# A change to a kernel

A Trainium2 kernel in Tile. Each change is traced through the code before it is run; then its result is given, and at the end why.

## The inputs

From the reference program:

~~~python
D_MODEL = 1024
BATCH = 1
SEQ = 512
DEPTH = 1
DEC_BATCH = 8
DEC_SEQ = 1
PAST_LEN = 2048
PAGE_SIZE = 128
HEAD_DIM = 64
ROPE_DIM = HEAD_DIM // 4
ROPE_THETA = 500000.0
DSWA_GROUPS = ((128, 1), (512, 4), (2048, 16))
HEADS_PER_GROUP = 4
N_GROUPS = len(DSWA_GROUPS)
A_HEADS = N_GROUPS * HEADS_PER_GROUP
A_QKV = A_HEADS * HEAD_DIM
A_OUT = HEADS_PER_GROUP * HEAD_DIM
BAND = 128
M_HEADS = 4
M_INNER = D_MODEL
M_DK = M_INNER // M_HEADS
M_DV = M_INNER // M_HEADS
CONV_W = 4
M_CHUNK = 64
D_FF = -(-(8 * D_MODEL) // (3 * 256)) * 256
PLE_DIM = 256
EPS = 1e-6
NEG = -1e30
OFF_AQ = 0
OFF_AK = OFF_AQ + A_QKV
OFF_AV = OFF_AK + A_QKV
OFF_MQ = OFF_AV + A_QKV
OFF_MK = OFF_MQ + M_INNER
OFF_MV = OFF_MK + M_INNER
OFF_MO = OFF_MV + M_INNER
OFF_MI = OFF_MO + M_INNER
OFF_MF = OFF_MI + M_HEADS
OFF_GA = OFF_MF + M_HEADS
OFF_GB = OFF_GA + D_MODEL
IN_COLS = OFF_GB + D_MODEL
kernel_name = 'dilated_swa_mlstm_hybrid_step'
~~~

The reference program's inputs, by name, type and shape:

~~~text
x_prompt: float32 [1, 512, 1024]
x_sample: float32 [8, 1, 1024]
cache_kv_w128: float32 [1, 8, 128, 2, 4, 64]
cache_kv_w512: float32 [1, 8, 512, 2, 4, 64]
cache_kv_w2048: float32 [1, 8, 2048, 2, 4, 64]
state_conv: float32 [1, 8, 3, 2048]
state_C: float32 [1, 8, 4, 256, 256]
state_n: float32 [1, 8, 4, 256]
state_m: float32 [1, 8, 4]
p_prompt: float32 [1, 1, 512, 256]
p_sample: float32 [1, 8, 1, 256]
norm_mix: float32 [1, 1024]
w_in: float32 [1, 1024, 8456]
conv_w: float32 [1, 4, 2048]
conv_b: float32 [1, 2048]
b_igate: float32 [1, 4]
b_fgate: float32 [1, 4]
mh_norm: float32 [1, 4, 256]
w_proj_a: float32 [1, 256, 1024]
w_proj_b: float32 [1, 1024, 1024]
w_out: float32 [1, 1024, 1024]
norm_ffn: float32 [1, 1024]
w_gate: float32 [1, 1024, 2816]
w_up: float32 [1, 1024, 2816]
w_down: float32 [1, 2816, 1024]
norm_ple: float32 [1, 1024]
w_ple_gate: float32 [1, 1024, 1024]
w_ple_proj: float32 [1, 256, 1024]
norm_final: float32 [1024]
~~~

## The kernel

This version passes the check below. Parts that the changes do not touch are left out, as marked.

~~~python
from contextlib import ExitStack
import numpy as np
import concourse.bass as bass
from concourse import mybir
F32 = mybir.dt.float32
F32R = mybir.dt.float32r
AF = mybir.ActivationFunctionType
ALU = mybir.AluOpType
AX = mybir.AxisListType
PSUM = bass.MemoryType.PSUM
DRAM = bass.MemoryType.DRAM
TP, TS = 512, 8
T = TP + TS
TH = T // 2
KD = 8
# ... lines 16 to 23 left out
def kernel_body(tc, a):
    nc = tc.nc
    with ExitStack() as ctx:
        const = ctx.enter_context(tc.tile_pool(name="const", bufs=1))
        sb = ctx.enter_context(tc.tile_pool(name="sb", bufs=1))
        psp = ctx.enter_context(tc.tile_pool(name="psp", bufs=1, space=PSUM))
# ... lines 30 to 42 stand in the diff
    def new(self, tile, tag, bufs):
        i = self.count.get(tag, 0)
        self.count[tag] = i + 1
        self.slot[tile.tensor.name] = (tag, i % bufs)
        return tile
    def cost(self, eng, op, out, aps, args):
        n = max(x.free_size() for x in aps)
        if eng == "pe":
            n = out.free_size()
            if op == "transpose":
                return max(256, 2 * n) / 2400.0
            return (max(256, n) if aps[1].dtype == F32R else max(512, 4 * n)) / 2400.0 + 0.006
        psum = any(x.space == PSUM for x in aps)
        ones = sum(x.free_size() == 1 for x in aps)
        if eng == "act":
            c = (0.06 if psum else 0.1) + n * 0.000834 + 0.093 * ones
            fn = args[2] if op == "activation" else None
            if fn in (AF.Sqrt, AF.Silu, AF.Exp, AF.Tanh):
                s = AF.Exp if fn == AF.Tanh else fn
                if s != self.table:
                    c += 1.3
                self.table = s
            return c
        if eng == "dve":
            if op == "reciprocal":
                return 0.07 + n * 0.0064
            fast = op in ("tensor_copy", "tensor_scalar", "memset") and not psum
            return 0.06 + 0.06 * ones + n * (0.00052 if fast else 0.00104)
        per = dict(tensor_tensor=0.0021, tensor_scalar=0.0037,
                   tensor_copy=0.0035, memset=0.001)
        return 0.08 + n * per[op]
    def last(self, d, k, eng):
        return max((t for e, t in d.get(k, {}).items() if e != eng), default=0.0)
    def start(self, eng, outs, ins):
        s = self.t[eng]
        for x in ins:
            s = max(s, self.last(self.wr, self.key(x), eng))
        for x in outs:
            k = self.key(x)
            s = max(s, self.last(self.wr, k, eng), self.last(self.rd, k, eng))
        return s
    def mark(self, eng, outs, ins, end):
        for x in ins:
            self.rd.setdefault(self.key(x), {})[eng] = end
        for x in outs:
            self.wr.setdefault(self.key(x), {})[eng] = end
    def emit(self, eng, op, args, kw):
        aps = [x for x in list(args) + list(kw.values()) if hasattr(x, "tensor")]
        outs = [aps[0]]
        if "accum_out" in kw:
            outs.append(kw["accum_out"])
        if op == "tensor_tensor_reduce":
            outs.append(args[-1])
        s = self.start(eng, outs, aps[1:])
        if op == "dma_start":
            self.t["sp"] = s + 0.06
            self.t["hw"] = max(self.t["hw"], s) + 0.45
# ... lines 100 to 106 stand in the diff
        return self.last(self.wr, self.key(x), None)
    def idle(self, tag, i, bufs):
        k = (tag, i % bufs)
        return max(self.last(self.wr, k, None), self.last(self.rd, k, None))
class Engine:
    def __init__(self, ck, name, e):
        self.ck, self.name, self.e = ck, name, e
    def __getattr__(self, op):
        fn = getattr(self.e, op)
        def call(*args, **kw):
            fn(*args, **kw)
            self.ck.emit(self.name, op, args, kw)
        return call
def _body(nc, a, const, sb, psp, drp):
    ck = Clock()
    V, S_, G_, PE, SP = (Engine(ck, n, e) for n, e in (
        ("dve", nc.vector), ("act", nc.scalar), ("pool", nc.gpsimd), ("pe", nc.tensor), ("sp", nc.sync)))
    NB = dict(raw=3, hi=3, lo=3, S=5, X=16, G=21, WK=4, OB=8, z=3, sw=1, zc=2, yc=2, y=4,
              P1=2, P2=2, cm=2, on=4, W0=2, W1=2, W2=2, W3=2, hm=2, sm=4, sm48=4,
              pp=2, b1=4)
    WIDTH = dict(W1=384, W2=256, W3=128, raw=512, hi=512, lo=512, zc=ZC, yc=ZC - 3)
    used = dict.fromkeys(("pp", "G", "WK", "b1", "z", "y", "zc", "yc", "S", "P1", "P2", "cm", "hm"), 0)
    def tl(tag, name, shape=None, dt=F32):
        w = WIDTH.get(tag, 520)
        if tag in used:
            used[tag] += 1
        return ck.new(sb.tile(list(shape or (128, w)), dt, name=name, tag=tag, bufs=NB[tag]), tag, NB[tag])
    def small(n, name):
        return tl("sm" if n <= 4 else "sm48", name, (128, n))
    def pair():
        used["pp"] += 1
        return ck.new(psp.tile([128, 2, 512], F32, name="pp", tag="pp", bufs=2), "pp", 2)
    def bank(shape=(128, 512)):
        used["b1"] += 1
        return ck.new(psp.tile(list(shape), F32, name="b1", tag="b1", bufs=4), "b1", 4)
    def f(x):
        return x.bitcast(F32)
    def p2(x):
        return x.rearrange("p (a b) -> p a b", a=2)
    def free(n, tag):
        used[tag] -= n
    SIDE, LIM, SLACK, THIN, BIAS, EVLIM = (PAR[k] for k in ("SIDE", "LIM", "SLACK", "THIN", "BIAS", "EVLIM"))
    def on(engs, *tiles, lim=None, **rooms):
# ... lines 150 to 156 stand in the diff
                i = ck.count.get(tag, 0)
                if any(ck.idle(tag, i + j, NB[tag]) > now + SLACK for j in range(n)):
                    return False
            if engs[0] == "pe":
                if ck.side > SIDE:
                    return False
                t = now
            else:
                t = min(ck.t[e] for e in engs)
                if t > now + (LIM if lim is None else lim):
                    return False
# ... lines 168 to 175 stand in the diff
        def spawn(self, gen, first=False):
            (self.evs if first else self.live).append([None, gen])
        def run(self):
            for q in (self.evs, self.live):
                for p in list(q):
                    while p[0] is None or p[0]():
                        try:
                            p[0] = next(p[1])
# ... lines 184 to 186 left out
    pr = Procs()
    idle = [0]
    def stall():
        t = ck.t["pe"]
        ck.side = 0.0
        feed()
        pr.run()
        if ck.t["pe"] == t:
# ... lines 195 to 213 stand in the diff
            SP.dma_start(dst, src)
            if then:
                then()
        pr.spawn(g())
    def pick(names, op, out, ins):
        def end(n):
            table, ck.table = ck.table, ck.table
            return ck.start(n, [out], ins) + ck.cost(n, op, out, [out] + ins, ()) + (BIAS if n == "dve" else 0.0)
        return min(names, key=end)
    ENG = dict(act=S_, dve=V, pool=G_)
    def copy(dst, src, names=("act", "dve")):
        n = pick(names, "tensor_copy", dst, [src])
        if n == "act":
            S_.copy(dst, src)
        else:
            ENG[n].tensor_copy(dst, src)
# ... lines 230 to 240 left out
    def square(dst, x):
        n = pick(("act", "pool"), "tensor_tensor", dst, [x])
        if n == "act":
            S_.activation(dst, x, AF.Square)
        else:
            G_.tensor_tensor(dst, x, x, op=ALU.mult)
    def split(hi, lo, src, scale=None):
        if scale is None:
            copy(hi, src)
            sub(lo, src, f(hi))
            return
        if pick(("act", "dve"), "tensor_scalar", hi, [src]) == "act":
            S_.activation(hi, src, AF.Copy, scale=scale)
        else:
            V.tensor_scalar(hi, src, scale, None, op0=ALU.mult)
        stt(lo, src, scale, f(hi), ALU.mult, ALU.subtract)
    def hl(src, tag, name, scale=None, w=520):
        hi = tl(tag, name + "h", (128, w), F32R)
        lo = tl(tag, name + "l", (128, w), F32R)
        split(hi, lo, src, scale)
        return hi, lo
    jobs, order = [], []
    order_pos = [0]
    copies = []
    for g, w in enumerate(WINS):
        for b in range(8):
            for r0 in range(0, w - 1, 256):
                copies.append((g, b, r0, min(w - 1, r0 + 256)))
    copies.reverse()
    def cache_copy():
# ... lines 271 to 278 stand in the diff
        return j
    def group(js):
        n = max(len(j["chunks"]) for j in js)
        for c in range(n):
            order.extend((j, c) for j in js if c < len(j["chunks"]))
    split_at, dma_at = [0], [0]
    raws, parts, kept = {}, {}, {}
    def dma_chunk():
        c = dma_at[0]
        j, ci = order[c]
        src, _, n = j["chunks"][ci]
        dma_at[0] += 1
        if j["keep"] and (j["keep"], ci) in kept:
            return
        if j["keep"]:
            kept[j["keep"], ci] = None
        raw = tl("raw", "raw", (128, 4, 128))
        SP.dma_start(raw[:, :n, :j["M"]], src)
        raws[c] = raw
    def split_chunk():
        c = split_at[0]
        j, ci = order[c]
        n, M, key = j["chunks"][ci][2], j["M"], j["keep"]
        split_at[0] += 1
        if c not in raws:
            parts[c] = kept[key, ci]
            return
        raw = raws.pop(c)[:, :n, :M]
        hi = tl(next(keeptags) if key else "hi", "whi", (128, 4, 128), F32R)
        lo = tl(next(keeptags) if key else "lo", "wlo", (128, 4, 128), F32R)
        split(hi[:, :n, :M], lo[:, :n, :M], raw)
        parts[c] = hi, lo
        if key:
            kept[key, ci] = hi, lo
    def feed(force=False):
# ... lines 314 to 320 stand in the diff
            dma_chunk()
    def have(r, k):
        return k in r if isinstance(r, dict) else k < len(r)
    def dense_to(end):
        for c in range(order_pos[0], end):
            order_pos[0] = c
            feed()
            j, ci = order[c]
            if j["i"] == 0:
                while used["pp"] >= 2:
# ... lines 331 to 333 left out
            src, k0, n = j["chunks"][ci]
            hi, lo = parts.pop(c)
            M, ps = j["M"], j["ps"]
            for kk in range(n):
# ... lines 338 to 340 left out
                pr.run()
                while not have(j["r"], k0 + kk):
                    stall()
                xh, xl = j["r"][k0 + kk]
                while max(ck.ready(x) for x in (hi, lo, xh, xl)) > ck.t["pe"]:
                    stall()
                s = ck.side
                for q, (w_, x_) in enumerate(((hi, xh), (hi, xl), (lo, xh))):
                    if q == 2:
                        feed()
                        pr.run()
                    for h in j["halves"]:
                        PE.matmul(ps[:M, h, :TH], w_[:, kk, :M], x_[:, h * TH:h * TH + TH],
# ... lines 354 to 361 stand in the diff
    def std(name, m):
        return [(a[name][m, hf], 4 * hf, 4) for hf in range(2)]
    xT = a["xT"]
    par = const.tile([128, 152], F32, name="par")
    gmix, gffn, gple, gfin = (par[:, 8 * i:8 * i + 8] for i in range(4))
    cw = par[:, 32:112].rearrange("p (m j) -> p m j", j=5)
# ... lines 368 to 373 left out
    eps_t = const.tile([128, 1], F32, name="eps_t")
# ... lines 375 to 378 left out
    flag = {}
    HS = [slice(h * TH, h * TH + TH) for h in range(2)]
    def norm(sq, name):
        yield on("pe", sq, b1=2)
        bk = [bank() for _ in range(2)]
        for h in range(2):
            PE.matmul(bk[h][:, :TH], ones, sq[:, HS[h]], start=True, stop=True)
        for h in range(2):
            S_.activation(rb[:, HS[h]], bk[h][:, :TH], AF.Sqrt, scale=1.0 / 1024, bias=eps_t)
# ... lines 388 to 390 left out
        flag[name] = True
# ... lines 392 to 396 left out
    def rows4(name, n=520):
        return tl("G", name, (4, n))
    drow = drp.tile([3, 4, 512], F32, name="drow")
    d24 = drp.tile([4, 24], F32, name="d24")
    s24b = const.tile([128, 4, 24], F32, name="s24b")
    ucol = const.tile([128, 4, 4], F32, name="ucol")
    def ev_gates(ps):
        yield on("act dve", ps, G=1)
# ... lines 405 to 411 stand in the diff
        ig = gt[0:4]
        lf, fz, ab, ez, nz = (rows4(n) for n in ("lf", "fz", "ab", "ez", "nz"))
        bcs, uu, cm, mt, wkr = (rows4(n) for n in ("bcs", "uu", "cm", "mt", "wkr"))
        bcs, uu, cm, wkr = (t[:, :TP] for t in (bcs, uu, cm, wkr))
        V.tensor_copy(fz, gt[32:36])
# ... lines 417 to 419 left out
        S_.activation(ez, ab, AF.Exp, scale=-1.0)
# ... lines 421 to 444 left out
        V.tensor_tensor_scan(cm, uu, uu, 0.0, op0=ALU.max, op1=ALU.max)
        yield on("dve")
        V.tensor_tensor(mt[:, :TP], bcs, cm, op=ALU.add)
        ncl = const.tile([4, 1], F32, name="ncl")
        V.tensor_scalar(ncl, cm[:, 511:512], -1.0, None, op0=ALU.mult)
# ... lines 450 to 456 left out
        S_.activation(wkr, uu, AF.Exp, bias=ncl)
        S_.activation(s24[:, 0:8], lfm, AF.Exp)
        S_.activation(s24[:, 8:16], s24[:, 8:16], AF.Exp)
        S_.activation(s24[:, 16:24], mt[:, TP:], AF.Exp, scale=-1.0)
# ... lines 461 to 468 left out
        SP.dma_start(drow[0], cm)
# ... lines 470 to 474 left out
        free(11, "G")
# ... lines 476 to 478 left out
        flag["rows"] = True
    def ev_rope(kind, g, i):
        def gen(ps):
            yield on("dve", rope, ps, lim=EVLIM, z=1)
            z = tl("z", "z")
            sw = tl("sw", "sw")
            V.stream_shuffle(p2(sw), ps, SW)
            V.tensor_tensor(p2(z), ps, p2(rC), op=ALU.mult)
            free(1, "pp")
            yield on("dve pool", sw)
            mul(sw, sw, rS)
            yield on("dve pool", sw, z)
            add(z, z, sw)
            yield on("act dve", z, G=2)
            hi, lo = (tl("G", "qk"[kind] + x, (128, TP), F32R) for x in "hl")
            if g == 0:
                split(hi, lo, z[:, :TP])
            else:
                split(*(t.rearrange("p (r j) -> p r j", r=4) for t in (hi, lo)),
# ... lines 498 to 505 left out
    def ev_va(g, i):
        def gen(ps):
            yield on("act dve", ps, lim=EVLIM, z=1)
# ... lines 509 to 514 left out
            yield on("pe", z, cst, b1=1, G=1)
            v = tl("G", "v", (128, 4, 128))
# ... lines 517 to 532 left out
    def load_wkb(h):
        yield lambda: "rows" in flag
# ... lines 535 to 537 left out
    def ev_conv(h, w, dt):
        m = 8 * w + 2 * h + dt
        def gen(ps):
            if w == 0 and dt == 1:
                pr.spawn(load_wkb(h))
            yield on("act dve", ps, lim=EVLIM, zc=1, yc=1)
            zc = tl("zc", "zc")
            y = tl("yc", "yc")
            zs = zc[:, ZO:ZC].rearrange("p (b j) -> p b j", j=4)
            copy(p2(zc[:, 3:523]), ps)
            free(1, "pp")
            G_.memset(zc[:, 0:3], 0.0)
            G_.tensor_copy(zs[:, :, 0:3], cst_s[:, m])
            G_.tensor_copy(zs[:, :, 3], zc[:, TP + 3:TP + 11])
            yield on("act", zc)
            S_.activation(y, zc[:, 0:ZC - 3], AF.Identity, scale=cw[:, m, 0:1], bias=cw[:, m, 4:5])
            for j in range(1, 4):
                yield on("dve", y)
                stt(y, zc[:, j:j + ZC - 3], cw[:, m, j:j + 1], y, ALU.mult, ALU.add)
            yield on("act", y)
            G_.tensor_copy(convo[:, m, 0:3], zc[:, TP:TP + 3])
            G_.tensor_copy(convo[:, m, 3:27].rearrange("p (b j) -> p b j", j=3), zs[:, :, 1:4])
            S_.activation(zc[:, 0:ZC - 3], y, AF.Tanh, scale=0.5)
            yield on("dve", zc)
            stt(y, zc[:, 0:ZC - 3], 1.0, y, ALU.add, ALU.mult)
            free(1, "zc")
            sc = (0.5, 1.0 / 32)[w]
            yield on("act dve", y, G=2)
            ml["qk"[w], h, dt] = hl(y[:, :TP], "G", "m" + "qk"[w], scale=sc, w=512)
            G_.tensor_scalar(qkm[:, h, w, dt], y[:, ZO:ZC - 3:4], sc, None, op0=ALU.mult)
            if w == 0:
                free(1, "yc")
            else:
# ... lines 571 to 576 left out
                yield on("pe", kw, b1=1, WK=2)
                hi = tl("WK", "kwh", (128, 4, 128), F32R)
                lo = tl("WK", "kwl", (128, 4, 128), F32R)
# ... lines 580 to 582 left out
                free(1, "yc")
                yield on("act dve", bk)
                split(hi, lo, bk)
# ... lines 586 to 588 left out
    def ev_vm(h, vt):
        def gen(ps):
            yield on("act dve", ps, lim=EVLIM, z=1)
# ... lines 592 to 595 left out
            if vt == 0:
                yield on("pe", z, b1=1, G=4)
                ml["vt", h] = [tuple(tl("G", n, (128, 2, 256), F32R) for n in ("vmh", "vml")) for _ in range(2)]
# ... lines 599 to 606 left out
            for q, (hi, lo) in enumerate(ml["vt", h]):
                c = slice(128 * vt, 128 * vt + 128)
                split(hi[:, :, c], lo[:, :, c], bk[:, 2 * q:2 * q + 2])
# ... lines 610 to 612 left out
    def ev_tanh(tag, key, scaled=True):
        room = {tag: 1} if tag in used else {}
        def gen(ps):
            if tag in ("P1", "P2"):
                yield lambda: ("loads", 3) in flag
            if scaled:
                yield on("act", ps, lim=EVLIM, **room)
                t = tl(tag, "th", (128, 520))
                S_.activation(p2(t), ps, AF.Tanh, scale=0.5)
                free(1, "pp")
            else:
                yield lambda: "r0" in flag
                yield on("dve", rb, lim=EVLIM, **room)
                t = tl(tag, "th", (128, 520))
                V.tensor_tensor(p2(t), ps, p2(rb), op=ALU.mult)
                free(1, "pp")
                yield on("act", t)
                S_.activation(t, t, AF.Tanh, scale=0.5)
            ml[key] = t
        return gen
    oas = const.tile([128, 2, 8], F32, name="oas")
    oaf = {}
    def attn_unit(i, lay, blk, P, o_sb, st):
        qs_ = slice(blk * 128, blk * 128 + 128)
        if lay == 0:
            k0 = max(0, blk - 1)
            n = (blk - k0 + 1) * 128
            parts = [(0, slice(k0 * 128, k0 * 128 + n), 0, n)]
            mask = cst[:, C_M0 + 256 - n:C_M0 + 256]
            vals = [(0, k) for k in range(k0, blk + 1)]
        else:
            n = 256
            parts = [(g, qs_, 128 * (g - 1), 128) for g in (1, 2)]
# ... lines 646 to 694 left out
        return sb.tile([128, n], F32, name=name, tag=name, bufs=1)
# ... lines 696 to 758 left out
        of = tl("on", "oaf", (128, 512))
# ... lines 760 to 765 left out
    def attn_sample():
# ... lines 767 to 834 left out
        V.tensor_reduce(mx[0:32], scf, axis=AX.X, op=ALU.max)
        V.tensor_scalar(mx[0:32], mx[0:32], -0.125, None, op0=ALU.mult)
        yield on("act", mx)
        S_.activation(scf, scf, AF.Exp, scale=0.125, bias=mx[0:32], accum_out=den[0:32])
# ... lines 839 to 863 left out
        V.tensor_reduce(oas, twv.rearrange("p i g b -> p i b g"), axis=AX.X, op=ALU.add)
        for bp in range(4):
            yield on("pe", *vb, b1=1)
            pv = bank((128, 2, 2, 2))
            for b in range(2):
                for i in range(2):
                    c = (2 * bp + b) * 4 + 2 * i
                    yield on("pe", pT)
                    yield lambda: ck.t["pe"] > ck.thin + THIN
                    ck.thin = ck.t["pe"]
# ... lines 874 to 876 left out
            free(3, "S")
            if bp < 3:
                yield on("sp", S=3)
# ... lines 880 to 886 left out
        flag["oas"] = True
    junk = const.tile([128, 256], mybir.dt.bfloat16, name="junk")
    def mlstm_sample(h):
        yield lambda: all(("k", h, dt) in ml for dt in range(2)) and "rows" in flag
        yield on("pe", qkm, b1=1, S=1)
        bk = bank((8, 2, 2, 128))
        rows = tl("S", "mrows", (8, 2, 256))
# ... lines 894 to 902 left out
        free(1, "S")
# ... lines 904 to 908 left out
        def load_qk(b):
            qb, kb = tl("P1", "qb", (128, 2, 256)), tl("P2", "kb", (128, 2, 256))
# ... lines 911 to 913 left out
        def load_c(b):
            ct = tl("S", "ct", (128, 2, 256))
# ... lines 916 to 918 left out
        def loads():
            for b in range(8):
                if b % 2 == 0:
                    yield on("sp", dr, P1=1, P2=1)
                    qks[b] = load_qk(b)
                yield on("sp", S=1)
                cts[b] = load_c(b)
            flag["loads", h] = True
        pr.spawn(loads())
        for b in range(8):
# ... lines 929 to 932 left out
            if pick(("act", "dve"), "tensor_scalar", cur, [cur]) == "act":
                S_.activation(cur, cur, AF.Copy, scale=s24b[:, h, b:b + 1])
# ... lines 935 to 943 left out
            if b % 2:
                free(1, "P1")
                free(1, "P2")
            store(a["C_s"][h, b], cur, lambda: free(1, "S"))
# ... lines 948 to 963 left out
        S_.activation(dn[:, 0:8], bk[:, 0:8], AF.Abs)
# ... lines 965 to 969 left out
    def mlstm_prompt(h):
        yield lambda: "rows" in flag and all((n, h, t) in ml for n in ("q", "k", "v", "kw") for t in range(2))
        yield on("sp", cm=2)
        cmb, emb = tl("cm", "cmb", (128, 512)), tl("cm", "emb", (128, 512))
        SP.dma_start(cmb, drow[0, h].partition_broadcast(128))
        SP.dma_start(emb, drow[1, h].partition_broadcast(128))
        for dt in range(2):
# ... lines 977 to 984 left out
            free(2, "WK")
# ... lines 986 to 990 left out
        flag[f"state{h}"] = True
        yield on("act", emb)
        S_.activation(emb, emb, AF.Exp, scale=-1.0)
        W = []
        def e_part(s):
            n = TP - 128 * s
            w = tl("hm", "Wf", (128, 512))
# ... lines 998 to 1001 left out
        yield on("dve", cmb, hm=1)
        w = e_part(0)
        for s in range(4):
            n = TP - 128 * s
            yield on("act", w)
            S_.activation(w[:, :n], w[:, :n], AF.Exp, scale=-1.0, bias=ucol[:, s, h:h + 1])
# ... lines 1008 to 1016 left out
            if s < 3:
                yield on("dve", hm=1)
# ... lines 1019 to 1022 left out
            hi = tl(f"W{s}", f"W{s}h", None, F32R)[:, :n]
            lo = tl(f"W{s}", f"W{s}l", None, F32R)[:, :n]
            yield on("act dve", w)
            split(hi, lo, w[:, :n])
            free(1, "hm")
            W.append((hi, lo, n))
            if s < 3:
                w = wn
        free(8, "G")
        nums = []
        sqh = None
        for vt in range(2):
            c = slice(128 * vt, 128 * vt + 128)
            yield on("pe", W[0][1], b1=2 - vt)
            nu = bank()
            if vt == 0:
                dn = bank()
            for s, (hi, lo, n) in enumerate(W):
# ... lines 1041 to 1049 left out
            yield on("act dve", nu, hm=1, y=1)
            hm = tl("hm", "hm")
            sq = tl("y", "sqh", (128, 512))
            copy(hm[:, :TP], nu)
            S_.activation(sq, nu, AF.Square)
            free(1, "b1")
            nums.append(hm)
            if vt == 0:
                sqh = sq
                yield on("act", dn)
                free(1, "cm")
                da = tl("cm", "da")
                S_.activation(da[:, :TP], dn, AF.Abs)
# ... lines 1063 to 1069 left out
        free(4, "G")
        yield on("act", da)
        S_.activation(da[:, :TP], da[:, :TP], AF.Square, scale=EPS ** 0.5)
# ... lines 1073 to 1084 left out
        S_.activation(da[:, TP:], dns[:, 0:8], AF.Square, scale=EPS ** 0.5)
# ... lines 1086 to 1088 left out
        S_.activation(da, da, AF.Sqrt)
# ... lines 1090 to 1092 left out
        for vt in range(2):
            og = ml["og", h, vt]
            yield on("dve pool", da, nums[vt])
            mul(nums[vt], nums[vt], da)
            yield on("dve", nums[vt], og)
            stt(og, og, 1.0, nums[vt], ALU.add, ALU.mult)
        free(2, "hm")
        free(2, "cm")
        ml["ob", h] = True
# ... lines 1102 to 1108 stand in the diff
    def j_attn(i, part):
        kind, g = divmod(part, 3)
        if kind < 2:
            j_w(6 * kind + 2 * g + i, ev_rope(kind, g, i))
        else:
            j_w(12 + 2 * g + i, ev_va(g, i))
    def j_mo(h, vt):
# ... lines 1116 to 1122 stand in the diff
                j_w(18 + 8 * w + 2 * h + dt, ev_conv(h, w, dt))
        for vt in range(2):
            j_w(34 + 2 * h + vt, ev_vm(h, vt))
# ... lines 1126 to 1132 stand in the diff
    j_mo(2, 0)
    j_head(1)
    j_mo(2, 1)
    j_head(2)
    j_mo(3, 0)
    j_mo(3, 1)
    j_head(3)
    RING = ("zc", "yc", "P1", "P2")
    for m in range(4):
        for w in range(2):
            j_w(50 + 8 * w + m, ev_tanh(RING[m % 4], ("g", w, m)))
    n_win = len(order)
    SP.dma_start(par, a["par"])
    xr = [tl("G", f"xr{k}") for k in range(KD)]
    for k in range(KD):
        SP.dma_start(xr[k], xT[:, k])
        if k in (0, 2, 5):
            dma_chunk()
    SP.dma_start(rope, a["rope"])
    SP.dma_start(cst, a["cst"])
    SP.dma_start(cst_s, a["sconv"])
    SP.dma_start(nst, a["sn"])
# ... lines 1155 to 1177 stand in the diff
            sq = tl("y", "sq")
            square(sq, xr[k])
            if k == 0:
                acc = sq
                continue
            yield on("dve pool", sq)
# ... lines 1184 to 1191 stand in the diff
    pr.spawn(chain(*[mlstm_prompt(h) for h in range(4)]))
    def ms():
        yield from mlstm_sample(0)
        yield lambda: all((k, g, 1) in attn for k in range(3) for g in range(3))
        yield from attn_sample()
        for h in range(1, 4):
            yield from mlstm_sample(h)
    pr.spawn(ms())
    dense_to(n_win)
    oa = []
    def mk_oa():
        yield lambda: 1 in oaf and "oas" in flag and "state3" in flag
        for i in range(2):
            yield on("act dve", oaf[i], WK=2)
            hi = tl("WK", "oah", None, F32R)
            lo = tl("WK", "oal", None, F32R)
            split(hi[:, :TP], lo[:, :TP], oaf[i])
            split(hi[:, TP:], lo[:, TP:], oas[:, i])
            oa.append((hi, lo))
# ... lines 1211 to 1213 left out
    def mk_ob():
        for h in range(4):
            yield lambda h=h: ("ob", h) in ml
            for vt in range(2):
                yield on("act dve", ml["og", h, vt], G=2)
                k = 2 * h + vt
                ob[k] = hl(ml["og", h, vt], "G", "ob", scale=mhh[:, k:k + 1])
    pr.spawn(mk_oa())
    pr.spawn(mk_ob())
    mixtags = iter(["G"] * 5 + ["W0"] * 2 + ["hm"] * 2 + ["cm"] * 2 + ["S"] * 2 + ["sw"] + ["X"] * 2)
    mix = []
    def ev_pa(m):
        def gen(ps):
            yield lambda: ("g", 0, m) in ml
            yield on("dve", ml["g", 0, m], lim=EVLIM, y=1)
# ... lines 1229 to 1233 left out
    def ev_pb(m):
        def gen(ps):
            yield lambda: ("g", 1, m) in ml
            yield on("dve", ml["g", 1, m], lim=EVLIM, z=1)
# ... lines 1238 to 1247 left out
            hi = tl(next(mixtags), "mixh", (128, 520), F32R)
            lo = tl(next(mixtags), "mixl", (128, 520), F32R)
            split(hi, lo, ta, 0.5)
            free(1, "y")
            mix.append((hi, lo))
        return gen
    OA, OBR = (lambda: oa), (lambda: ob)
    for m in range(8):
        job([(a["w_pa"][m], 0, 2)], OA, ev_pa(m))
        job(std("w_pb", m), OBR, ev_pb(m))
        if m + 4 < 8:
            for w in range(2):
                j_w(50 + 8 * w + m + 4, ev_tanh(RING[m % 4], ("g", w, m + 4)))
    hres, xs2, xs3 = [], [], []
    ssq = {}
    def add_sq(x, name, w=520):
# ... lines 1264 to 1267 left out
        n, acc = ssq.get(name, (0, sq))
# ... lines 1269 to 1272 left out
    def next_norm(name):
        yield lambda: ssq.get(name, (0, 0))[0] == 8
        yield from norm(ssq[name][1], name)
    xres = {}
    def ev_out(m):
        def gen(ps):
            ht = xres.pop(m)
            yield on("dve", ht, lim=EVLIM)
            V.tensor_tensor(p2(ht), ps, p2(ht), op=ALU.add)
            free(1, "pp")
            hres.append(ht)
            load_xres(m + 3)
            yield on("act dve", ht)
            xs2.append(hl(ht, "X", "x2", scale=gffn[:, m:m + 1]))
            yield from add_sq(ht, "r2")
        return gen
    def load_xres(m):
        if m < 8:
            xres[m] = tl("OB", "h1")
            SP.dma_start(xres[m], xT[:, m])
    def ev_down(m):
        def gen(ps):
            yield on("dve", ps, lim=EVLIM)
# ... lines 1296 to 1302 stand in the diff
    g2 = [job(std("w_out", m), MIX, ev_out(m), group=1) for m in range(2)]
    group(g2)
# ... lines 1305 to 1317 stand in the diff
                V.tensor_tensor(p2(sg), ps, p2(rb), op=ALU.mult)
                free(1, "pp")
                yield on("act", sg)
                S_.activation(sg, sg, AF.Silu)
            else:
                yield on("act", ps, lim=EVLIM, y=1)
                sg = tl("y", "sg")
                S_.activation(p2(sg), ps, AF.Silu)
                free(1, "pp")
            sgs[j] = sg
# ... lines 1328 to 1334 stand in the diff
            us = tl("z", "us")
# ... lines 1336 to 1342 stand in the diff
            hi = tl(next(hidtags), "hidh", (128, 520), F32R)
            lo = tl(next(hidtags), "hidl", (128, 520), F32R)
            split(hi, lo, us)
# ... lines 1346 to 1357 stand in the diff
            for q in js:
                group([q])
    for m in range(8):
        job([(a["w_down"][m, :, 4 * c:4 * c + min(4, NFF - 4 * c)], 4 * c, min(4, NFF - 4 * c)) for c in range(6)],
            HID, ev_down(m))
    n_down = len(order)
    pe = []
    ppt = {}
    def load_pe():
        for k in range(2):
            yield on("sp", z=1)
            t = tl("z", "pt")
            SP.dma_start(t, a["pT"][:, k])
            yield on("act dve", t)
            pe.append(hl(t, "on", "pe"))
            free(1, "z")
# ... lines 1374 to 1380 stand in the diff
        return gen
    sq_last = {}
    def ev_pg(m, h):
        def gen(ps):
            ps = ps[:, h]
            yield lambda: "r3" in flag
            yield on("dve", rb, lim=EVLIM, z=1)
# ... lines 1388 to 1391 left out
            S_.activation(gs, gs, AF.Tanh, scale=0.5)
            if m == 7:
                S_.activation(warm, eps_t, AF.Sqrt)
            yield on("dve", gs, ppt[m])
            stt(gs, gs, 1.0, ppt[m][:, HS[h]], ALU.add, ALU.mult)
            hm = hres[m][:, HS[h]]
            yield on("dve", gs)
            stt(hm, gs, 0.5, hm, ALU.mult, ALU.add)
            free(1, "z")
            if m < 7:
                yield from add_sq(hm, ("r4", h), TH)
            else:
                yield on("act pool", hm, y=1)
                sq_last[h] = tl("y", "sql")[:, :TH]
                square(sq_last[h], hm)
        return gen
    def last_norm(h):
        yield lambda: ssq.get(("r4", h), (0, 0))[0] == 7
# ... lines 1410 to 1419 left out
        S_.activation(rl, bk[:, :TH], AF.Sqrt, scale=1.0 / 1024, bias=eps_t)
        yield on("dve", rl)
        V.reciprocal(rl, rl)
        free(1, "b1")
        for m in range(8):
            yield on("dve", rl, hres[m])
            hm = hres[m][:, HS[h]]
# ... lines 1427 to 1433 stand in the diff
    for h in range(2):
        for m in range(8):
            job(std("w_pg", m), X3, ev_pg(m, h), half=h, keep=("pg", m))
            if h == 0 and m + 2 < 8:
                job([(a["w_pp"][m + 2], 0, 2)], PEI, ev_pp(m + 2))
    dense_to(n_out - 18)
    for m in range(3):
        load_xres(m)
    dense_to(n_out)
    SP.dma_start(a["conv"], convo)
# ... lines 1444 to 1450 stand in the diff
    dense_to(n_down)
    pr.spawn(next_norm("r3"))
    rb2 = tl("y", "rb2")
    for h in range(2):
        pr.spawn(last_norm(h))
    dense_to(len(order))
    while pr.evs or pr.live:
        stall()
    while copies:
        cache_copy()
def _rope():
    c = np.zeros((128, 1040), np.float32)
    half = 8
    inv = np.power(500000.0, -np.arange(half, dtype=np.float64) / half).astype(np.float32)
# ... lines 1465 to 1492 left out
def _tiles(w, nk=4):
    K, N = w.shape
    t = w.reshape(K // (128 * nk), nk, 128, N // 128, 128)
    return np.ascontiguousarray(t.transpose(3, 0, 2, 1, 4))
def _layout(i):
# ... lines 1498 to 1514 left out
    w = i["w_in"][0]
    d["w_in"] = _tiles(np.concatenate([w[:, :6400], w[:, 6408:]], 1))
# ... lines 1517 to 1523 left out
    d["w_gate"] = _tiles(i["w_gate"][0])
    d["w_up"] = _tiles(i["w_up"][0])
# ... lines 1526 to 1541 left out
def _results(o):
# ... lines 1543 to 1547 left out
    for g, w in enumerate(WINS):
        keep = min(w, 512)
        out.append(kv[512 - keep:512, :, g][None, None])
        new = kv[512:, :, g].reshape(8, 1, 2, 4, 64)
        out.append(np.concatenate([o[f"kvout{g}"].reshape(8, w - 1, 2, 4, 64), new], 1)[None])
    cv = o["conv"]
    out.append(cv[:, :, 0:3].transpose(2, 1, 0).reshape(3, 2048)[None, None])
    out.append(cv[:, :, 3:].reshape(128, 16, 8, 3).transpose(2, 3, 1, 0).reshape(8, 3, 2048)[None])
    out.append(o["C_p"].reshape(4, 256, 256)[None, None])
    out.append(o["C_s"].transpose(1, 0, 4, 3, 2).reshape(8, 4, 256, 256)[None])
    n = o["n"].transpose(3, 1, 2, 0).reshape(9, 4, 256)
    out.append(n[0][None, None])
    out.append(n[1:][None])
    out.append(o["m_p"].reshape(1, 1, 4))
    out.append(o["m_s"].T[None])
    return tuple(np.ascontiguousarray(t) for t in out)
def _build(nc, d, tile_context):
    aps = {}
    for n, v in d.items():
        aps[n] = nc.dram_tensor(f"in_{n}", v.shape, mybir.dt.from_np(v.dtype), kind="ExternalInput").ap()
    for n, s in _OUT.items():
        aps[n] = nc.dram_tensor(f"out_{n}", s, F32, kind="ExternalOutput").ap()
    with tile_context(nc) as tc:
        kernel_body(tc, aps)
def kernel(**inputs):
    import concourse.bacc as _bacc
    import concourse.tile as _tile
    from concourse.bass_utils import run_bass_kernel_spmd as _run
# ... lines 1576 to 1580 left out
~~~

## The check

Each version is built for the chip and then run in the instruction-level simulator with its race detector on. The run must end, and the outputs must be finite and agree with the reference within bounds. A version can fail by a data race, a semaphore race, a deadlock, NaN or inf, wrong values, a read of memory that it has not written, or a refusal by the build. The simulator fills memory that was never written with NaN and refuses most reads of bytes that still belong to an earlier tile. Tile gives a tile its slot at its first write; tiles of one tag take their slots in the order in which the code first writes them, while other ready work may be reordered; a deadlock over slots is found when the kernel is built.

## Change 1, to the kernel above

~~~diff
--- before.py
+++ after.py
@@ -30,13 +30,13 @@
         drp = ctx.enter_context(tc.tile_pool(name="drp", bufs=1, space=DRAM))
         ctx.enter_context(tc.manual_schedule())
         _body(nc, a, const, sb, psp, drp)
-PAR = dict(SIDE=0.5, LIM=0.6, SLACK=0.3, THIN=1.2, BIAS=0.3, EVLIM=2.0)
+PAR = dict(SIDE=0.5, LIM=1.0, SLACK=1.0, THIN=0.8, BIAS=0.3, EVLIM=2.0)
 class Clock:
     LAT = 0.12
     def __init__(self):
         self.t = dict(pe=0.0, act=0.0, dve=0.0, pool=0.0, sp=0.0, hw=0.0, dma=0.0)
         self.slot, self.count, self.wr, self.rd = {}, {}, {}, {}
-        self.side, self.thin, self.table = 0.0, 0.0, None
+        self.side, self.thin, self.cold, self.table = 0.0, 0.0, 10.0, None
     def key(self, ap):
         n = ap.tensor.name
         return self.slot.get(n, n)
@@ -100,7 +100,13 @@
             self.t["dma"] = max(self.t["dma"], self.t["hw"]) + args[0].nbytes() / 360e3
             self.mark("dma", outs, aps[1:], self.t["dma"] + 1.7)
             return
-        end = s + self.cost(eng, op, aps[0], aps, args)
+        cost = self.cost(eng, op, aps[0], aps, args)
+        if eng == "pe":
+            if s > self.t[eng] + 1.5:
+                self.cold = s + 3.3
+            if s < self.cold:
+                cost *= 2
+        end = s + cost
         self.t[eng] = end
         self.mark(eng, outs, aps[1:], end + self.LAT)
     def ready(self, x):
@@ -150,7 +156,7 @@
         engs = engs.split()
         def ok():
             for tag, n in rooms.items():
-                if used[tag] + n > NB[tag]:
+                if tag in used and used[tag] + n > NB[tag]:
                     return False
             now = ck.t["pe"]
             for tag, n in rooms.items():
@@ -168,8 +174,6 @@
                 t = max(t, now) + 0.1
             return all(ck.ready(x) <= t for x in tiles)
         return ok
-    def due(c):
-        return c
     class Procs:
         def __init__(self):
             self.evs, self.live = [], []
@@ -195,19 +199,9 @@
             ck.t["pe"] += 0.1
             idle[0] += 1
             if idle[0] > 2000:
-                dump()
+                raise RuntimeError("no process can go on")
         else:
             idle[0] = 0
-    def dump():
-        print(used, ck.t)
-        for p in pr.evs + pr.live:
-            g = p[1]
-            t = []
-            while g is not None and hasattr(g, "gi_frame") and g.gi_frame is not None:
-                t.append((g.gi_code.co_name, g.gi_frame.f_lineno))
-                g = g.gi_yieldfrom if g.gi_yieldfrom is not None else g.gi_frame.f_locals.get(".0")
-            print(p[0], t)
-        raise SystemExit
     def store(dst, src, then=None):
         def g():
             yield on("sp", src)
@@ -271,8 +265,8 @@
         if copies:
             g, b, r0, r1 = copies.pop()
             SP.dma_start(a[f"kvout{g}"][b, r0:r1], a[f"cache{g}"][b, r0 + 1:r1 + 1])
-    def job(chunks, rhs, evac, M=128, group=None, half=None, keep=None, mark=None):
-        j = dict(chunks=chunks, rhs=rhs, evac=evac, M=M, keep=keep, mark=mark, halves=(0, 1) if half is None else (half,), nk=sum(c[2] for c in chunks), i=0)
+    def job(chunks, rhs, evac, M=128, group=None, half=None, keep=None):
+        j = dict(chunks=chunks, rhs=rhs, evac=evac, M=M, keep=keep, halves=(0, 1) if half is None else (half,), nk=sum(c[2] for c in chunks), i=0)
         jobs.append(j)
         if group is None:
             order.extend((j, c) for c in range(len(chunks)))
@@ -314,7 +308,7 @@
         while split_at[0] < min(len(order), order_pos[0] + 3):
             while dma_at[0] < min(len(order), split_at[0] + 3):
                 dma_chunk()
-            if split_at[0] > order_pos[0] and split_at[0] in raws and not on("act dve", raws[split_at[0]])():
+            if split_at[0] > order_pos[0] and split_at[0] in raws and not on("act dve", raws[split_at[0]], hi=1, lo=1)():
                 break
             split_chunk()
         while dma_at[0] < min(len(order), split_at[0] + 3):
@@ -354,8 +348,6 @@
                                   start=(j["i"] == 0 and q == 0), stop=(j["i"] == j["nk"] - 1 and q == 2))
                     ck.side = 0.0
                 j["i"] += 1
-                if j["mark"] is not None:
-                    j["mark"].append(j["i"])
             if j["i"] == j["nk"]:
                 pr.spawn(j["evac"](ps[:M, :, :TH]), first=True)
         order_pos[0] = end
@@ -405,7 +397,9 @@
         gt = tl("G", "gt", (36, 520))
         copy(p2(gt), ps)
         free(1, "pp")
-        yield lambda: "r0" in flag
+        pr.spawn(gate_rows(gt))
+    def gate_rows(gt):
+        yield lambda: len(xs) == KD
         yield on("dve", rb, G=10)
         V.tensor_tensor(gt, gt, rb[:36], op=ALU.mult)
         V.tensor_scalar(gt, gt, gbias, None, op0=ALU.add)
@@ -1102,7 +1096,7 @@
     def chain(*gens):
         for g in gens:
             yield from g
-    xs0, xs, mark0 = [], [], []
+    xs0, xs = [], []
     X0, X = (lambda: xs0), (lambda: xs)
     def j_w(m, evac):
         job(std("w_in", m), X, evac)
@@ -1116,7 +1110,9 @@
         j_w(42 + 2 * h + vt, ev_tanh("OB", ("og", h, vt)))
     group([job([(a["wg"][:, 0:4], 0, 4), (a["wg"][:, 4:8], 4, 4)], X0, ev_gates, M=36, group=1),
            job(std("w_in", 42), X0, ev_tanh("OB", ("og", 0, 0), False), group=1)])
-    job(std("w_in", 43), X0, ev_tanh("OB", ("og", 0, 1), False), mark=mark0)
+    for m in (1, 2):
+        job(std("w_in", 42 + m), X0, ev_tanh("OB", ("og", m // 2, m % 2), False))
+    n_pre = len(order)
     def j_head(h):
         for w in range(2):
             for dt in range(2):
@@ -1126,7 +1122,6 @@
     for p in range(9):
         j_attn(0, p)
     j_head(0)
-    j_mo(1, 0)
     for p in range(9):
         j_attn(1, p)
     j_mo(1, 1)
@@ -1155,23 +1150,25 @@
     V.memset(eps_t, EPS)
     V.memset(ones, 1.0)
     warm = const.tile([128, 1], F32, name="warm")
-    S_.activation(warm, eps_t, AF.Tanh)
+    S_.activation(warm, eps_t, AF.Sqrt)
+    X0T = ["WK"] * 4 + ["S"] * 5 + ["P1"] * 2 + ["P2"] * 2 + ["cm"] * 2 + ["hm"]
+    x0tags = iter(X0T)
     def prep():
         for k in range(KD):
             yield on("act dve", xr[k], par)
-            xs0.append(hl(xr[k], "X", "x", scale=gmix[:, k:k + 1]))
-    def renorm(src, gain, parts, mark, out, last=None):
+            parts = [tl(next(x0tags), "x0", (128, 520), F32R) for _ in range(2)]
+            split(*parts, xr[k], gmix[:, k:k + 1])
+            xs0.append(parts)
+    def renorm(src, gain, tag, out):
         for k in range(KD):
-            yield lambda: len(mark) > k
             yield on("dve", rb, src[k], y=1)
             t = tl("y", "xn")
             V.scalar_tensor_tensor(t, src[k], gain[:, k:k + 1], rb, op0=ALU.mult, op1=ALU.mult)
-            yield on("act dve", t)
-            split(*parts[k], t)
-            free(1, "y")
-            out.append(parts[k])
-        if last:
-            last()
+            pr.spawn(norm_parts(t, tag, out))
+    def norm_parts(t, tag, out):
+        yield on("act dve", t)
+        out.append(hl(t, tag, "xn"))
+        free(1, "y")
     def first_norm():
         for k in range(KD):
             yield on("act pool", xr[k], y=1)
@@ -1184,8 +1181,11 @@
             add(acc, acc, sq)
             free(1, "y")
         yield from norm(acc, "r0")
-        yield from renorm(xr, gmix, xs0, mark0, xs)
+        yield from renorm(xr, gmix, "X", xs)
         free(8, "G")
+        yield lambda: order_pos[0] >= n_pre
+        for t in X0T:
+            free(1, t)
     pr.spawn(prep())
     pr.spawn(first_norm())
     pr.spawn(chain(attn_prompt(0), attn_prompt(1)))
@@ -1296,7 +1296,7 @@
             V.tensor_tensor(p2(hres[m]), ps, p2(hres[m]), op=ALU.add)
             free(1, "pp")
             yield on("act dve", hres[m])
-            xs3.append(hl(hres[m], "X", "x3", scale=gple[:, m:m + 1]))
+            xs3.append(hl(hres[m], "G", "x3", scale=gple[:, m:m + 1]))
             yield from add_sq(hres[m], "r3")
         return gen
     MIX = lambda: mix
@@ -1305,13 +1305,14 @@
     for m in range(2, 8):
         job(std("w_out", m), MIX, ev_out(m))
     n_out = len(order)
-    hidtags = iter(["G"] * 21 + ["WK"] * 4 + ["S"] * 5 + ["sw"] * 1 + ["P1"] * 2 + ["P2"] * 2 + ["cm"] * 2
-                   + ["hm"] * 2 + ["W0"] * 2 + ["zc"] * 2 + ["yc"] * 2)
+    hidtags = iter(["G"] * 5 + ["WK"] * 4 + ["S"] * 5 + ["sw"] * 1 + ["P1"] * 2 + ["P2"] * 2 + ["cm"] * 2
+                   + ["hm"] * 2 + ["W0"] * 2 + ["zc"] * 2 + ["yc"] * 2 + ["X"] * 16)
     hid = []
     sgs = {}
+    NPRE = 2
     def ev_gate(j):
         def gen(ps):
-            if j == 0:
+            if j < NPRE:
                 yield lambda: "r2" in flag
                 yield on("dve", rb, lim=EVLIM, y=1)
                 sg = tl("y", "sg")
@@ -1328,7 +1329,7 @@
         return gen
     def ev_up(j):
         def gen(ps):
-            if j == 0:
+            if j < NPRE:
                 yield lambda: "r2" in flag
             yield lambda: j in sgs
             yield on("dve", sgs[j], ps, lim=EVLIM, z=1)
@@ -1336,7 +1337,7 @@
             V.tensor_tensor(p2(us), ps, p2(sgs.pop(j)), op=ALU.mult)
             free(1, "pp")
             free(1, "y")
-            if j == 0:
+            if j < NPRE:
                 yield on("dve pool", us, rb)
                 mul(us, us, rb)
             yield on("act dve", us)
@@ -1346,12 +1347,12 @@
             free(1, "z")
             hid.append((hi, lo))
         return gen
-    xn2, mark2 = [], []
+    xn2 = []
     XN = lambda: xn2
     X2, X3, HID = (lambda: xs2), (lambda: xs3), (lambda: hid)
     for j in range(NFF):
-        x_, mk = (X2, mark2) if j == 0 else (XN, None)
-        js = [job(std("w_gate", j), x_, ev_gate(j), group=1), job(std("w_up", j), x_, ev_up(j), group=1, mark=mk)]
+        x_ = X2 if j < NPRE else XN
+        js = [job(std("w_gate", j), x_, ev_gate(j), group=1), job(std("w_up", j), x_, ev_up(j), group=1)]
         if j == 0:
             group(js)
         else:
@@ -1374,7 +1375,7 @@
     def ev_pp(m):
         def gen(ps):
             yield on("act dve", ps)
-            t = tl("G", "ppt")
+            t = tl("X", "ppt")
             copy(p2(t), ps)
             free(1, "pp")
             ppt[m] = t
@@ -1427,7 +1428,7 @@
             stt(hm, hm, gfin[:, m:m + 1], rl, ALU.mult, ALU.mult)
             store(a["y"][m][:, HS[h]], hres[m][:, HS[h]])
     PEI = lambda: pe
-    keeptags = iter(["G"] * 13 + ["WK"] * 4 + ["S"] * 5 + ["P1"] * 2 + ["P2"] * 2 + ["cm"] * 2 + ["hm"] * 2
+    keeptags = iter(["X"] * 8 + ["G"] * 5 + ["WK"] * 4 + ["S"] * 5 + ["P1"] * 2 + ["P2"] * 2 + ["cm"] * 2 + ["hm"] * 2
                     + ["W0"] * 2)
     for m in range(2):
         job([(a["w_pp"][m], 0, 2)], PEI, ev_pp(m))
@@ -1444,7 +1445,7 @@
     SP.dma_start(a["n"], nout)
     def norm2():
         yield from next_norm("r2")
-        yield from renorm(hres, gffn, xs2, mark2, xn2)
+        yield from renorm(hres, gffn, "G", xn2)
     pr.spawn(norm2())
     dense_to(n_down - 12)
     pr.spawn(load_pe())
~~~

### Trace

1. The diff in order.
- PAR: `LIM`, `SLACK` and `THIN` change. Clock gains `cold`, which doubles the modelled PE cost. Both steer emission order only.
- `on`: the room count is skipped for a tag that is not in `used`.
- `due`, `dump` and `mark` go; a stuck scheduler raises instead.
- `feed`: a split made ahead also asks `hi=1, lo=1`.
- `ev_gates`: its second half becomes the process `gate_rows`, which waits for `len(xs) == KD`.
- Prefix jobs: `w_in` 43 and 44 run on `X0`; `j_mo(1, 0)` goes.
- `warm` takes Sqrt.
- Raw x parts move from tag X to WK, S, P1, P2, cm and hm. `renorm` allocates fresh tiles (X first, G later) and spawns `norm_parts`.
- `xs3` moves X to G; `hidtags` uses 5 G and ends in 16 X; `NPRE = 2`; `ppt` moves to X; `keeptags` is 8 X plus 5 G.

2. Names. `mark0`, `mark2` and `mark=` vanish from every printed job call. `renorm(src, gain, tag, out)` is called with `(xr, gmix, "X", xs)` and `(hres, gffn, "G", xn2)`, which matches. No printed line calls `due` or `dump`. `n_pre` is a local of `_body` set before any process runs. This closes on the printed lines.

3. Does `hi=1` break `on`? `used` has no "hi", so the first loop now skips it; the second reads `ck.count.get(tag, 0)` and `NB["hi"]` = 3. A false answer only breaks when `split_at[0] > order_pos[0]`, so the current chunk is always split. Closed: no starvation.

4. Raw parts. `X0T` holds 4+5+2+2+2+1 = 16 tags, and `prep` takes two for each of 8 k. The limits are WK 4, S 5, P1 2, P2 2, cm 2, hm 2, so every part has a slot at once. Width is 520; these tags already carry 520-wide tiles (`oah`, `mixh`, `th`, `da`, `hm`), so no slot grows. `split(*parts, xr[k], gmix[...])` puts the gain in `scale`, and `xh, xl = j["r"][...]` unpacks the two-element list.

5. Could a later user take those slots before PE has read them? Printed users that run beside the window jobs ask for room: `WK=2`, `S=1`, `P1=1, P2=1`, `cm=2`, `hm=1`. The ring gates in P1 and P2 wait for `("loads", 3)`. `free(1, t)` for the sixteen comes after `order_pos[0] >= n_pre`, so every prefix matmul has been emitted by then. Tile's slot wait then points only at earlier instructions. The attention lines that are left out cannot be followed; the verdict does not lean on them.

6. Prefix jobs and PSUM pairs. Gates and 42 take both `pp` pairs. The gates evacuate with a copy and free one; 43 takes it. Job 44 waits at `used["pp"] >= 2` until 42 or 43 evacuates, and both wait for `"r0"`. Does r0 need a pair? `norm` asks `b1=2` and runs from `stall()` through `pr.run()`. It needs only the squares. So r0 comes, 42 drains, 44 starts. For m=1 and 2 the keys are `("og", 0, 1)` and `("og", 1, 0)`; the removed `j_mo(1, 0)` computed `w_in` 44 for that same key. Each key is still made once.

7. `gate_rows`. It multiplies by `rb` after all eight `xs` exist, which implies r0. G then: xr 8 (perhaps freed), gt 1, plus 10 gives 19 of 21. Can ropes take the room first? A rope needs a full pass over `xs`, so it cannot finish before `len(xs)` is 8; `gate_rows` becomes eligible first. Should it be beaten on the DVE limit for a while, ropes hold slots two at a time and the rows wait for attention to free some. The full release lines of attention are left out, so this stays a small remaining doubt rather than a finding.

8. `renorm` and its spawned tails. `renorm` writes `t` on VectorE, then `norm_parts(t, tag, out)` splits it and appends. Does the order of `out` hold? Tails are appended to `live` in k order and scanned in that order, and t of k is written before t of k+1 on the same engine clock. If k fails its test, k+1, scanned after it, sees the same or a later product and the same clocks unless another process between them runs. Processes spawned between two tails would have to move the PE clock just there. For the second call, nothing printed is spawned in between until `load_pe`, which issues no matmul. An order swap is possible in principle, but nothing printed produces one.

9. The tag y during `renorm`: each trip asks `y=1` of 4 and its tail frees it with `free(1, "y")`. The tails' test asks only for ACT or DVE. With gates 0 and 1 holding two, the remaining ones still cycle. `free(8, "G")` may precede the last tail, but the tail reads `t`, not `xr`, and the reads of `xr` are already emitted. Closed.

10. X over the whole kernel, 16 slots. `xs` takes 16; mix takes 2 after the window jobs have read `xs`; `xs2` takes 16, its last pair (m=7) needing the mix pair, which w_out 7 has already read when `ev_out(7)` runs. hid reaches X at list index 5+4+5+1+2+2+2+2+2+2+2 = 29, that is j=14; `xs2` is last read at j=1. NFF is 22, so 44 tiles are drawn from 45 tags. Then ppt 8 plus keep 8 is 16. These need hid released, and the splits run at most two chunks past `order_pos`. The first kept chunk follows two `w_pp` chunks, so it is split only once all down matmuls have been emitted. No cycle.

11. G, 21 slots. ob 16 and mix 5 are read by w_pb and w_out before r2 can be complete. Then xn2 16 plus hid 5 = 21. `xs3` 16 starts at `ev_down(0)`, after every gate and up matmul has read xn2, beside hid 5: 21. The five kept G tiles follow the down matmuls and replace hid: 16+5 = 21. keeptags: 8+5+4+5+2+2+2+2+2 = 32, against 8 m times 2 chunks times hi and lo = 32. Exact.

12. hid reaches WK, S, sw, P1 and the rest earlier (index 5, not 21). Their last owners are `oa`, mix, the ring gates and the C_s buffers with their stores. All matmul and evacuation readers are emitted before w_gate starts, since w_out needed all of mix. A store still running only delays a write through Tile's dependency.

13. `NPRE = 2` arithmetic. For j=0 and 1 the operand is `xs2` = h·gffn; the gate multiplies by `rb` before Silu, and up multiplies `us` by `rb`. From j=2, `xn2` carries `rb`. j=2 stalls until xn2 has entry k, and `norm2` is spawned before `dense_to(n_down - 12)`. r3 overwrites `rb` only after all down evacuations. PSUM: gates 0 and up 0 hold both pairs until r2, which uses b1. Values agree.

14. `warm` with Sqrt reads `eps_t`, written by `V.memset(eps_t, EPS)` before it. The Trainium skill's page "ScalarE: Activation LUTs" says a table switch costs time, and that the compiler places the loads; so values do not change.

15. Weighing: the riskiest new access is the reuse of X and G by hid, ppt, kept weights and `xs3`; the exact counts of 16 and 21 and the bounded lookahead `order_pos[0] + 3` close it. Remaining doubts are the append order of `norm_parts`, and G room for `gate_rows`. No certain fault was found, and a pass is forecast.

Verdict before the run: it passes the check (chance of passing: 80 in 100).

### Result

The version passed the check.

## Why change 1 passed

A near version deadlocked:

~~~text
DeadlockException: Deadlock detected!
Tile qb_4586 (needed by I-4588, InstDMACopy from kernel.py::120) is waiting for a slot of tag 'P1' of pool 'sb' (bufs=2); all of that tag's slots are held by qb_4488, qb_4496.
If the tiles on a line above must be live at the same time, raise bufs= for their tag or give some of them another tag.
  line 1589, in kernel: _build(nc, d, _tile.TileContext)
  line 1581, in _build: with tile_context(nc) as tc:
~~~

From that version to this one (the hunks that bear on the fault; 11 others are left out):

~~~diff
--- before.py
+++ after.py
@@ -1033,7 +1024,4 @@
                 w = wn
         free(8, "G")
-        for t in X0T:
-            if t in used:
-                free(1, t)
         nums = []
         sqh = None
~~~

The place most easily broken is the hand count `used`, which guards slots lent to the raw x parts. `X0T` raises it sixteen times through `tl`, two of those in P1. `first_norm` lowers it sixteen times, once in the whole kernel, after `yield lambda: order_pos[0] >= n_pre`. `yield on("sp", dr, P1=1, P2=1)` then admits a new `qb` only when one of the two P1 slots is free by count.

The near version ran `for t in X0T` with `free(1, t)` inside `mlstm_prompt`, which `chain` runs for four heads. Its own `X0T`, and whether it also had the release in `first_norm`, are not printed. With the `X0T` printed above, each head lowers P1 by two, and at most one of the four releases can match the borrowed parts. The room test could then pass while two `qb` tiles still had reads to be emitted. `ck.idle` sees only accesses already emitted, so it could not help.

The message shows that state: `qb_4586` waits for P1 with bufs=2, both slots held by `qb_4488` and `qb_4496`. Which later instruction closed the cycle is not printed; likely the reads of a held `qb` were emitted behind the load. The deciding rule is in the code: each `free` must match one `tl`. The build found the cycle, so no program reached a chip.

The trace in hindsight. The forecast was right. Steps 4 and 5 decided it: sixteen tags for sixteen tiles, users that ask for room, and a release after the prefix. Step 5 did not ask whether that release runs exactly once, which is what the near version got wrong.

Step 8 is false in "move the PE clock just there": `on` takes `t = min(ck.t[e] for e in engs)` before the maximum with `now`, so an ACT or VectorE instruction emitted between two tails can also raise the limit. Step 1 is too narrow in "Both steer emission order only": through `pick` the modelled clocks also choose the engine of a copy, a split or a square. The pass settles the append order and the G room of step 7 for this schedule only. Step 5 left the attention users open, and step 7 the attention releases, because those lines are left out.

To carry over. When borrowed slots are returned through a hand-kept count, count how often the returning line runs over the whole kernel, including generators chained per head, against the allocations it matches.
